# A change to a kernel

A Trainium2 kernel in raw Bass. Each change is traced through the code before it is run; then its result is given, and at the end why.

## The inputs

From the reference program:

~~~python
D_MODEL = 1024
BATCH = 1
SEQ = 1024
DEPTH = 1
DEC_BATCH = 1
DEC_SEQ = 1024
PAST_LEN = 128
MIX_W = D_MODEL
POOL_W = MIX_W // 2
N_POOL = 4
POOL_GROUP = POOL_W // N_POOL
POOL_WINDOWS = (2, 4, 8, 16)
HEAD_DIM = 64
N_HEADS = (MIX_W - POOL_W) // HEAD_DIM
N_KV = 2
GROUP = N_HEADS // N_KV
Q_W = N_HEADS * HEAD_DIM
KV_W = N_KV * HEAD_DIM
IN_W = POOL_W + Q_W + 2 * KV_W
AX_DIM = HEAD_DIM // 2
ROPE_THETA = 10000.0
GRID_W = 64
Q_BLOCK = 128
D_FF = ((8 * D_MODEL // 3 + 255) // 256) * 256
PLE_DIM = 256
EPS = 1e-6
kernel_name = "hybrid_pool_gqa_axial_encoder"
_drawn_inputs = setup_inputs
def setup_inputs(seed: int = 0) -> dict:
    key = jax.random.key(seed)
    ks = jax.random.split(key, 24)
    f32 = jnp.float32
    def nrm(k, shape, scale):
        return jax.random.normal(k, shape, f32) * scale
    def gain(k, shape):
        return 1.0 + 0.05 * jax.random.normal(k, shape, f32)
    return {
        "x_prompt": nrm(ks[0], (BATCH, SEQ, D_MODEL), 1.0),
        "x_sample": nrm(ks[1], (DEC_BATCH, DEC_SEQ, D_MODEL), 1.0),
        "p_prompt": nrm(ks[2], (DEPTH, BATCH, SEQ, PLE_DIM), 1.0),
        "p_sample": nrm(ks[3], (DEPTH, DEC_BATCH, DEC_SEQ, PLE_DIM), 1.0),
        "ln_mix_pre": gain(ks[4], (DEPTH, D_MODEL)),
        "ln_mix_post": gain(ks[5], (DEPTH, D_MODEL)),
        "w_in": nrm(ks[6], (DEPTH, D_MODEL, IN_W), D_MODEL ** -0.5),
        "pool_w": nrm(ks[7], (DEPTH, N_POOL, POOL_GROUP, POOL_GROUP), POOL_GROUP ** -0.5),
        "pool_scale": gain(ks[8], (DEPTH, POOL_W)),
        "q_norm": gain(ks[9], (DEPTH, HEAD_DIM)),
        "k_norm": gain(ks[10], (DEPTH, HEAD_DIM)),
        "w_out": nrm(ks[11], (DEPTH, MIX_W, D_MODEL), MIX_W ** -0.5),
        "ln_ffn_pre": gain(ks[12], (DEPTH, D_MODEL)),
        "ln_ffn_post": gain(ks[13], (DEPTH, D_MODEL)),
        "w_gate": nrm(ks[14], (DEPTH, D_MODEL, D_FF), D_MODEL ** -0.5),
        "w_up": nrm(ks[15], (DEPTH, D_MODEL, D_FF), D_MODEL ** -0.5),
        "w_down": nrm(ks[16], (DEPTH, D_FF, D_MODEL), D_FF ** -0.5),
        "w_ple_proj": nrm(ks[17], (DEPTH, PLE_DIM, D_MODEL), PLE_DIM ** -0.5),
        "w_ple_gate": nrm(ks[18], (DEPTH, D_MODEL, D_MODEL), D_MODEL ** -0.5),
        "b_ple_gate": nrm(ks[19], (DEPTH, D_MODEL), 0.02),
    }
def setup_inputs(seed=0):
    import zlib
    import numpy as np
    out = dict(_drawn_inputs(seed))
    spreads = {}
    factors = {'q_norm': 8.0, 'k_norm': 8.0, 'b_ple_gate': 29.053}
    for name, (base, spread) in spreads.items():
        noise = np.random.default_rng([zlib.crc32(name.encode()), seed]).standard_normal(out[name].shape)
        drawn = base * np.exp(spread * noise) if base else spread * noise
        out[name] = __import__('jax').numpy.asarray(drawn.astype(out[name].dtype))
    for name, factor in factors.items():
        out[name] = (out[name] * factor).astype(out[name].dtype)
    return out
~~~

## The kernel

This version passes the check below. Parts that the changes do not touch are left out, as marked.

~~~python
import itertools
from collections import namedtuple
from contextlib import ExitStack
import numpy as np
import concourse.bass as bass
from concourse import mybir
F32 = mybir.dt.float32
F32R = mybir.dt.float32r
BF16 = mybir.dt.bfloat16
ALU = mybir.AluOpType
ACT = mybir.ActivationFunctionType
AX = mybir.AxisListType
# ... lines 13 to 15 left out
NSEQ = 2
# ... lines 17 to 23 left out
NH = 8
# ... lines 25 to 109 left out
    last = NSEQ * NH - 1
# ... lines 111 to 118 left out
def encoder_layer(nc, x, xt, p, ident_d, cos_d, sin_d, edge_d, g_mix_pre, g_mix_post, w_in, pool_w,
# ... lines 120 to 131 left out
    with top:
# ... lines 133 to 149 left out
        def alone(e):
            e.sem_inc(waited[e], 1)
        def stage_end(e):
# ... lines 153 to 155 left out
            alone(e)
# ... lines 157 to 159 left out
        one = ExitStack()
# ... lines 161 to 200 left out
        scales = sb(s_c, "scales", [P, 512])
# ... lines 202 to 208 left out
        atb = sb(s_c, "atb", [P, 2, 512])
# ... lines 210 to 244 left out
        two = ExitStack()
# ... lines 246 to 294 left out
        S = {n: sem(n) for n in (
# ... lines 296 to 301 left out
            "o_out", "misc_done", "misc_free", "qh_ready", "o_added", "m_ready", "xd_in0", "xd_in1",
# ... lines 303 to 313 left out
        later = {**{f"op_in{i}": (f"strip_in{i}", 32) for i in range(NP)}, "fhi_out0": ("strip_in7", 32),
# ... lines 315 to 317 left out
                 "scales_in": ("x_root", NSEQ * NT), "scales_made": ("k_sums", NSEQ * NT),
                 "o_scaled": ("q_sums", NSEQ * NT),
# ... lines 320 to 327 left out
        def on(name):
            return S[later[name][0]]
        def at_least(name, n):
            return on(name), later[name][1] + n
# ... lines 332 to 365 left out
        def own_rows(hc):
            return slice(HD, P) if hc // 2 % 2 else slice(0, HD)
# ... lines 368 to 373 left out
        def _(sp):
# ... lines 375 to 396 left out
            const(rope_c[:], cos_d)
            const(rope_s[:], sin_d)
            const(edge[:], edge_d.partition_broadcast(P))
            const(gqk[:, 0, :], q_norm.partition_broadcast(P))
            const(gqk[:, 1, :], k_norm.partition_broadcast(P))
            const(pscale[:], pool_scale)
            const(gpost2[:], g_ffn_post)
            const(bgate[:], b_pgate)
            def second_out(n):
                t, b = n - NT, n % 2
                sp.wait_ge(S["u_stored"], n + 1)
                sp.dma_start(u_d[:, :, t * P:(t + 1) * P], ubuf[:, b]).then_inc(S[f"u_st{b}"], 16)
                sp.wait_ge(S["q_rope"], n + 1)
                sp.dma_start(q_d[t], qbuf[:, b].rearrange("p h d -> p (h d)")).then_inc(S[f"q_st{b}"], 16)
            sp.wait_ge(S["x_sum"], 1)
            rows_in(1)
            for n in range(2, NSEQ * NT):
                sp.wait_ge(S["ht_split"], n - 1)
                turned_in(n)
                sp.wait_ge(S["x_sum"], n)
                rows_in(n)
                if n - 5 >= NT:
                    second_out(n - 5)
            for n in range(NSEQ * NT - 5, NSEQ * NT):
                second_out(n)
            stage_end(sp)
            for b in range(2):
                sp.wait_ge(S[f"u_st{b}"], 16 * (NT // 2))
                sp.wait_ge(S[f"q_st{b}"], 16 * (NT // 2))
            for k in range(6):
                out_strip(k)
            def scales_through(hc):
                sp.wait_ge(*at_least("scales_made", hc + 1))
                sp.dma_start(r_d[hc], recip[:, hc % 2]).then_inc(on("scales_out"), 16)
            def scales_in(hc):
                sp.wait_ge(*at_least("scales_out", 16 * (hc + 1)))
                sp.wait_ge(*at_least("o_scaled", hc))
                sp.dma_start(scales[own_rows(hc)], r_d[hc].rearrange("p t -> (p t)").partition_broadcast(HD))\
                    .then_inc(on("scales_in"), 16)
            def cross(hc):
                sp.wait_ge(S["o_out"], hc + 1)
                sp.wait_ge(S["o_added"], hc)
                sp.dma_start(crossed[own_rows(hc)], ot[other_rows(hc)]).then_inc(on("crossed_in"), 16)
            def attended_out(hc):
                h, half = divmod(hc, 2)
                sp.wait_ge(*at_least("o_scaled", hc + 1))
                sp.dma_start(c_d[h // NH, own_rows(hc), KG + h % NH // 2, half * 512:(half + 1) * 512],
                             atb[own_rows(hc), half]).then_inc(on(f"at_out{half}"), 16)
            def pooled_out(job):
                s, (k, half) = job // NH, divmod(job % NH, 2)
                sp.wait_ge(S["misc_free"], MISC[("pool", job)] + 1)
                sp.dma_start(c_d[s, :, k, half * 512:(half + 1) * 512], plb[:, half]).then_inc(on(f"pl_out{half}"), 16)
            def mixed_in(n):
                s, t = n // NT, TILES[n % NT]
                sp.dma_start(ctraw(n).rearrange("p (k n) -> p k n", n=P), c_d[s, :, :, t * P:(t + 1) * P])\
# ... lines 452 to 461 stand in the diff
                if h % 2 and 3 <= h < NH + 3:
                    m = (h - 3) // 2
                    sp.wait_ge(S["qh_ready"], 2 * (h - 1))
                    sp.dma_start(heads[:, :, 2 * m:2 * m + 2, :].rearrange("p t h d -> p t (h d)"),
                                 q_d[:, :, 2 * m * HD:(2 * m + 2) * HD].rearrange("t p n -> p t n"))\
                        .then_inc(on("q_back"), 16)
                block_out(2 * h)
                if h % 2 and h < NH:
                    sp.wait_ge(S["m_ready"], h + 1)
                    sp.dma_start(chan[:, h // 2, PAD:PAD + SEQ], u_d[:, h // 2, :]).then_inc(on("chan_in"), 16)
                pooled_out(h)
                if h == NH + 4:
                    for half in range(2):
                        sp.wait_ge(*at_least(f"at_out{half}", 16 * NH))
                        sp.wait_ge(*at_least(f"pl_out{half}", 16 * NH // 2))
                    sp.wait_ge(S["strip_split"], KT + 2)
                    mixed_in(0)
                    mixed_in(1)
            for k in range(6, KT):
# ... lines 481 to 486 stand in the diff
                sp.dma_start(xs_d[:, n % 2, :], x[n // NT * NT + TILES[n % NT]]).then_inc(S[f"xd_in{n % 2}"], 16)
            attended_out(last - 1)
            sp.dma_start(gpost[:], g_mix_post.partition_broadcast(P)).then_inc(S["gains_in"], 16)
            for half in range(2):
                sp.wait_ge(*at_least(f"pl_out{half}", 16 * NSEQ * NH // 2))
            sp.dma_start(gffn[:], g_ffn_pre).then_inc(S["gains_in"], 16)
# ... lines 493 to 499 stand in the diff
                sp.dma_start(x1t_d[c, :, :, o:o + P], x1t[:]).then_inc(S["x1_stored"], 16)
            def store_rows(pair):
                s, o, b = pair // (NT // 2), pair % (NT // 2) * P, pair % 2
                sp.wait_ge(S["h2_out"], 2 * pair + 2)
                for m, rows in ((0, h2a[:, b, 0:KG]), (5, h2a[:, b, KG:KT]), (3, h2b[:, b, KG:KT])):
                    sp.dma_start(h2f_d[s, :, m, :, o:o + P], rows).then_inc(S[f"h2_st{b}"], 16)
            def store_forms(pair, which):
                s, o, b = pair // (NT // 2), pair % (NT // 2) * P, pair % 2
                for w in which:
                    sp.wait_ge(S["h2_forms"], 4 * pair + w + 1)
                    m, form = ((4, 2), (1, 0), (2, 1), (6, 3))[w]
                    sp.dma_start(h2f_d[s, :, m, :, o:o + P], forms[:, b, form]).then_inc(S[f"h2_st{b}"], 16)
            def weights_in(u, m):
                if u.n:
                    before = 2 * u.n + m - 3
                    if before >= 0:
                        sp.wait_ge(S["w_split"], NP * (before // 2) + (NP if before % 2 else 3))
                landed = S[f"raw_w{half_at(u, m)}"]
                for nh in range(2):
                    if u.down:
                        r0, c0 = (NJ * m + DPART0[u.seq][u.part]) * P, (KG * nh + 2 * u.q) * P
                        sp.dma_start(down_view(u, m)[:, nh, 0:u.nk].rearrange("p k x n -> p k (x n)"),
                                     w_down[r0:r0 + u.nk * P, c0:c0 + 2 * P].rearrange("(k p) n -> p k n", p=P))\
                            .then_inc(landed, 16)
                    else:
                        c0 = (u.j + NJ * nh) * P
                        for x, w in enumerate((w_gate, w_up)):
                            sp.dma_start(gate_view(u, m)[:, nh, x],
                                         w[m * KG * P:(m + 1) * KG * P, c0:c0 + P]
                                         .rearrange("(k p) n -> p k n", p=P)).then_inc(landed, 16)
            def stage_in(use, src):
                kind, n = USES[max(use - 3, POST_SQ - 1)]
                if kind == "piece":
                    sp.wait_ge(S["stg_free"], PIECES[max(use - 2, POST_SQ)])
                else:
                    sp.wait_ge(S["x2_out"], 16 * (n + 1))
                dst = stg[:, use % 3, 0:src.shape[1] * src.shape[2]]
                sp.dma_start(dst.rearrange("p (k n) -> p k n", n=src.shape[2]), src)\
                    .then_inc(S[f"stg_in{use % 3}"], 16)
            def fill_in(f, i):
                s, part = divmod(f, 5)
                if part:
                    k0, nk = DPART0[s][part - 1], DPART[s][part - 1]
                    sp.wait_ge(S["step_done"], NP * (FIRST_OF[f] - 1) + i + 1)
                    sp.dma_start(reg[:, 0:nk, i].rearrange("p k e n -> p k (e n)").bitcast(F32),
                                 fff_d[s, :, FORM[i], k0:k0 + nk].rearrange("p k e n -> p k (e n)"))\
                        .then_inc(on(f"op_in{i}"), 16)
                    return
                for n in range(len(fill_pieces(f))):
                    piece_in(f, i * len(fill_pieces(f)) + n)
            def piece_in(f, q):
                i, n = divmod(q, len(fill_pieces(f)))
                k, size = fill_pieces(f)[n]
                if q >= FILL_SLOTS:
# ... lines 554 to 556 left out
                elif f:
                    sp.wait_ge(*at_least(f"fhi_out{q - 3}", hi_landed(q - 3, HI_USES * NG)))
# ... lines 559 to 561 left out
                sp.dma_start(fill_slot(q).rearrange("p (k n) -> p k n", n=CH), h2f_d[f // 5, :, FORM[i], k:k + size, :])\
                    .then_inc(on(f"fs_in{q % FILL_SLOTS}"), 16)
            def forms_landed(f):
# ... lines 565 to 569 left out
                for k in range(3):
                    sp.wait_ge(*at_least(f"fhi_out{k}", hi_landed(k, HI_USES * (NG * s + pairs))))
            def ff_rows(u, at, forms, e):
                return fff_d[u.seq, :, at:at + forms, u.j, e, :]
            def hi_out(u, r):
# ... lines 575 to 582 left out
                sp.dma_start(ff_rows(u, at, forms, e), src.bitcast(F32)).then_inc(on(f"fhi_out{slot}"), 16)
# ... lines 584 to 590 left out
            def ahead_in(n, src):
                use = PLE_USE + n
                if n < 3:
                    sp.wait_ge(*at_least(f"fhi_out{n}", hi_landed(n, HI_USES * NG * NSEQ)))
# ... lines 595 to 613 left out
            def proj_in(m):
# ... lines 615 to 617 left out
                else:
                    sp.wait_ge(*at_least("ps_split", m - 1))
                sp.dma_start(praw[:, m % 2].rearrange("p (k n) -> p k n", n=P),
                             w_proj[:, n * P:(n + 1) * P].rearrange("(k p) n -> p k n", p=P))\
                    .then_inc(on(f"pr_in{m % 2}"), 16)
# ... lines 623 to 648 left out
            for n in range(NSEQ * NT):
                sp.wait_ge(S["c_split"], min(n + 2, NSEQ * NT))
                if n == 4:
                    for half in range(2):
                        sp.wait_ge(*at_least(f"at_out{half}", 16 * NSEQ * NH))
# ... lines 654 to 799 left out
            alone(sp)
        @block.gpsimd
        def _(pool):
            step = Signal(S["step_g"])
            def go(ins):
                step.by(ins)
                pool.wait_ge(step.sem, step.value)
                alone(pool)
            nc.gpsimd.memset(chan[:], 0.0).then_inc(S["pads_set"], 1)
            stage_end(pool)
            def windows(job):
                grp, hf = job % NH // 2, job % 2
                u = chan[:, grp, :]
                t0 = hf * 512
                w = WINDOWS[grp]
                if job >= NH:
                    pool.wait_ge(*at_least("chan_in", 16 * (grp + 1)))
                    alone(pool)
                lo, hi = 8, 520
                reach = []
                for lev in range(grp, -1, -1):
                    reach.insert(0, (lo, hi))
                    d = 2 ** lev // 2 if lev else 0
                    lo, hi = lo - d, hi + d
                for lev in range(grp + 1):
                    a, b = reach[lev]
                    out = win_s[:, lev % 2, a:b]
                    if lev == 0:
                        go(nc.gpsimd.tensor_tensor(out, u[:, t0 + a - 1:t0 + b - 1],
                                                   u[:, t0 + a:t0 + b], ALU.add))
                    else:
                        d = 2 ** lev // 2
                        prev = win_s[:, (lev - 1) % 2, :]
                        go(nc.gpsimd.tensor_tensor(out, prev[:, a - d:b - d], prev[:, a + d:b + d],
                                                   ALU.add))
                s = win_s[:, grp % 2, :]
                m = win_s[:, (grp + 1) % 2, :]
                at = 8 if hf == 0 else 512
                go(nc.gpsimd.tensor_tensor(s[:, at:at + PAD], s[:, at:at + PAD],
                                           edge[:, grp, hf, :], ALU.mult))
                go(nc.gpsimd.tensor_scalar(s[:, 8:520], s[:, 8:520], 1.0 / w, None, ALU.mult))
                go(nc.gpsimd.tensor_tensor(m[:, 8:520], s[:, 8:520],
                                           u[:, PAD + t0:PAD + t0 + 512], ALU.subtract))
                if job >= 1:
                    pool.wait_ge(S["misc_done"], MISC[("pool", job - 1)] + 1)
                    alone(pool)
                go(nc.gpsimd.tensor_copy(mt_hl[:, 0, :], m[:, 8:520]))
                nc.gpsimd.tensor_tensor(mt_hl[:, 1, :], m[:, 8:520], mt_hl[:, 0, :].bitcast(F32),
                                        ALU.subtract).then_inc(S["m_ready"], 1)
            def add_parts(hc):
                half, rows = hc % 2, own_rows(hc)
                pool.wait_ge(S["qh_ready"], min(2 * (hc // 2 + 3), 2 * NSEQ * NH))
                alone(pool)
                if hc % 2:
                    pool.wait_ge(S["m_ready"], min(hc // 2 + 2, NSEQ * NH))
                    alone(pool)
                pool.wait_ge(*at_least("crossed_in", 16 * (hc + 1)))
                alone(pool)
                pool.wait_ge(*at_least(f"at_out{half}", 16 * (hc // 2)))
# ... lines 859 to 864 stand in the diff
                    pool.wait_ge(*at_least("q_back", 16 * (h % NH // 2 + 1)))
                    alone(pool)
                pool.wait_ge(S["misc_done"], MISC[("q", h - 1, half if h > 1 else 1)] + 1)
                alone(pool)
                rows = heads[:, 4 * half:4 * half + 4, h % NH, :]
                go(nc.gpsimd.tensor_copy(qh[:, half, :, 0, :].bitcast(F32R), rows))
                nc.gpsimd.tensor_tensor(qh[:, half, :, 1, :], rows, qh[:, half, :, 0, :],
                                        ALU.subtract).then_inc(S["qh_ready"], 1)
            for h in range(NSEQ * NH):
                for half in range(2):
                    if h + 1 < NSEQ * NH:
                        q_split(h + 1, half)
                if h:
                    add_parts(2 * h - 2)
                windows(h)
                if h:
                    add_parts(2 * h - 1)
            add_parts(2 * NSEQ * NH - 2)
            stage_end(pool)
            add_parts(2 * NSEQ * NH - 1)
            def sums(u, which):
                n = u.n
                s0, s1 = sum_block(u, 0), sum_block(u, 1)
                if which == 0:
                    pool.wait_ge(*half_landed(u, 0))
                    if n:
                        pool.wait_ge(S["w_split"], NP * (n - 1) + 4)
                    ins = nc.gpsimd.tensor_tensor(s0, raw_block(u, 0, 0), raw_block(u, 1, 0), ALU.subtract)
                elif which == 1:
                    pool.wait_ge(*half_landed(u, 1))
                    if n:
                        pool.wait_ge(S["w_split"], NP * (n - 1) + 6)
                    pool.wait_ge(S["w_sums"], 4 * n + 1)
                    ins = nc.gpsimd.tensor_tensor(s1, raw_block(u, 1, 1), s0, ALU.subtract)
                elif which == 2:
                    ins = nc.gpsimd.tensor_tensor(raw_block(u, 1, 0), raw_block(u, 1, 0), raw_block(u, 1, 1),
                                                  ALU.add)
                else:
                    pool.wait_ge(S["w_split"], NP * n + 2)
                    ins = nc.gpsimd.tensor_tensor(s1, raw_block(u, 0, 1), s1, ALU.subtract)
                ins.then_inc(S["w_sums"], 1)
            def forms_of(u, which):
                n = NG * u.seq + u.j
                if which == 0:
                    pool.wait_ge(S["ff_done"], 4 * n + 3)
                    ins = nc.gpsimd.tensor_tensor(ev[:, 1, 1], ev[:, 1, 0], ev[:, 2, 0], ALU.subtract)
                elif which == 1:
                    pool.wait_ge(S["t_done"], 4 * n + 1)
                    ins = nc.gpsimd.tensor_tensor(ev[:, 2, 0], ev[:, 2, 0], g11[:], ALU.subtract)
                elif which == 2:
                    pool.wait_ge(S["t_done"], 4 * n + 2)
                    ins = nc.gpsimd.tensor_tensor(ev[:, 2, 1], ev[:, 1, 0], ev[:, 2, 0], ALU.subtract)
                else:
                    pool.wait_ge(S["ff_done"], 4 * n + 4)
                    pool.wait_ge(S["t_done"], 4 * n + 3)
                    ins = nc.gpsimd.tensor_tensor(ev[:, 0, 1], ev[:, 0, 0], ev[:, 2, 1], ALU.subtract)
# ... lines 921 to 925 left out
            def forms_made(pair):
# ... lines 927 to 929 left out
                alone(pool)
                pool.wait_ge(S["h2_out"], 2 * pair + 2)
                alone(pool)
# ... lines 933 to 935 left out
                alone(pool)
                nc.gpsimd.tensor_tensor(made[:, 1], hi[:, KG:KT], made[:, 0], ALU.subtract).then_inc(S["h2_forms"], 1)
                pool.wait_ge(S["h2_forms"], 4 * pair + 3)
                alone(pool)
                nc.gpsimd.tensor_tensor(made[:, 3], lo[:, KG:KT], made[:, 1], ALU.subtract).then_inc(S["h2_forms"], 1)
            pool.wait_ge(S["gains_in"], 32)
            alone(pool)
            for half in range(2):
                pool.wait_ge(*at_least(f"at_out{half}", 16 * NSEQ * NH))
                alone(pool)
                pool.wait_ge(*at_least(f"pl_out{half}", 16 * NSEQ * NH // 2))
                alone(pool)
            for n in range(NSEQ * NT):
                pool.wait_ge(S["x1_out"], n + 1)
                pool.wait_ge(S["h2_out"], n)
                nc.gpsimd.tensor_tensor(xg[:], x1t[:], gffn[:].unsqueeze(2).to_broadcast([P, KT, P]), ALU.mult)\
# ... lines 952 to 954 left out
                if n == 9:
                    pool.wait_ge(S["strip_split"], 2 * KT)
                    alone(pool)
# ... lines 958 to 988 left out
        def _(pe):
# ... lines 990 to 1161 left out
            def product(u, i, between=None):
                st, chain = NP * u.n + i, CHAIN[i]
                pe.wait_ge(S["w_split"], st + 1)
                if FIRST_OF[u.fill] == u.n:
                    if u.down:
                        pe.wait_ge(*at_least(f"op_in{i}", 16 * (4 * u.seq + u.part + 1)))
# ... lines 1168 to 1217 left out
            def embed_tile(m):
                pe.wait_ge(S["pp_split"], m // KT + 1)
                pe.wait_ge(*at_least("ps_split", m + 1))
# ... lines 1221 to 1266 left out
        def _(act):
# ... lines 1268 to 1379 left out
            def o_out(hc):
                act.wait_ge(S["pv_done"], hc + 1)
                if hc >= 1:
                    act.wait_ge(*at_least("crossed_in", 16 * hc))
                    act.wait_ge(S["o_added"], hc)
                copy(ot[:], ps[:, 6, :]).then_inc(S["o_out"], 1)
            def pooled(job):
                half, k = job % 2, job % NH // 2
                misc_wait(("pool", job))
                act.wait_ge(*at_least(f"pl_out{half}", 16 * (job // 2)))
# ... lines 1390 to 1393 left out
            def concat_hi(n):
                act.wait_ge(*at_least(f"ct_in{n % 2}", 16 * (n // 2 + 1)))
# ... lines 1396 to 1457 left out
            def fill_hi(f, i):
# ... lines 1459 to 1470 left out
                for n, (k, size) in enumerate(fill_pieces(f)):
                    q = i * len(fill_pieces(f)) + n
                    act.wait_ge(*at_least(f"fs_in{q % FILL_SLOTS}", fill_landed(f, q)))
# ... lines 1474 to 1489 left out
            def ff_hi(u, r):
# ... lines 1491 to 1493 left out
                act.wait_ge(*at_least(f"fhi_out{slot}", hi_landed(slot, use)))
# ... lines 1495 to 1592 left out
            def proj_hi(m):
# ... lines 1594 to 1597 left out
                act.wait_ge(*at_least(f"pr_in{m % 2}", 16 * (m // 2 + 1)))
                copy(psp[:, m % 2, 0], praw[:, m % 2]).then_inc(on("ps_hi"), 1)
# ... lines 1600 to 1651 left out
        def _(dve):
# ... lines 1653 to 1661 left out
            def head_sums(src, h, done):
                a = tmp_a[:, 0:h, :]
                go(V.tensor_tensor(a, src, src, ALU.mult))
                V.tensor_reduce(small[:, 6:6 + h], a, AX.X, ALU.add).then_inc(done, 1)
            def head_norm_rope(src, h, gain, t, out, rooted, n):
# ... lines 1667 to 1669 left out
                go(V.tensor_tensor(src, src, r.unsqueeze(2).to_broadcast([P, h, HD]), ALU.mult))
                go(V.tensor_tensor(src, src, gqk[:, gain:gain + 1, :].to_broadcast([P, h, HD]), ALU.mult))
                two = lambda ap: ap.rearrange("p h (d e) -> p h d e", e=2)
                row = lambda tb: tb[:, t:t + 1, :].unsqueeze(3).to_broadcast([P, h, HD // 2, 2])
                V.tensor_tensor(two(a), two(src), row(rope_c), ALU.mult)
                go(V.tensor_tensor(two(b), two(src), row(rope_s), ALU.mult))
# ... lines 1676 to 1685 left out
            def strip(k):
                dve.wait_ge(S["strip_hi"], k + 1)
                V.scalar_tensor_tensor(out=win[:, 1, k, :], in0=strip_place(k),
                                       scalar=gin[:, k:k + 1], in1=f(win[:, 0, k, :]),
                                       op0=ALU.mult, op1=ALU.subtract).then_inc(S["strip_split"], 1)
            def v_lo(n):
                dve.wait_ge(S["k_raw"], n + 1)
                V.scalar_tensor_tensor(
                    out=values[:, n, :, 1, :], in0=ps[:, (4, 0)[n % 2], KV_W:2 * KV_W].rearrange("p (k d) -> p k d", k=NKV),
                    scalar=small[:, 2 + n % 2:3 + n % 2], in1=f(values[:, n, :, 0, :]),
                    op0=ALU.mult, op1=ALU.subtract).then_inc(S["v_split"], 1)
            def k_rows(n, ropes):
                dve.wait_ge(S["q_rope"], ropes)
                head_sums(ktok[:], NKV, S["k_sums"])
                go(head_norm_rope(ktok[:], NKV, 1, n % NT, ktok[:], S["k_root"], n))
                dve.wait_ge(S["k_turned"], n)
                wide = ktok[:].unsqueeze(2).to_broadcast([P, NKV, 2, HD])
                go(V.tensor_copy(kstack[:, :, 0:2, :].bitcast(F32R), wide))
                V.tensor_tensor(kstack[:, :, 2:4, :], wide, kstack[:, :, 0:2, :], ALU.subtract)\
                    .then_inc(S["k_stack"], 1)
            def q_sum(n):
                dve.wait_ge(S["q_out"], n + 1)
                head_sums(qtok[:], NH, S["q_sums"])
            def q_rows(n):
                t, b = n % NT, n % 2
                out = heads[:, t]
                if n >= NT:
                    dve.wait_ge(S[f"q_st{b}"], 16 * (t // 2))
                    out = qbuf[:, b]
                head_norm_rope(qtok[:], NH, 0, t, out, S["q_root"], n).then_inc(S["q_rope"], 1)
            turned_lo(0)
            for cols, made, split in ((slice(POOL_W + Q_W, IN_W), "early_hi", "early_lo"),
                                      (slice(0, POOL_W + Q_W), "strip_hi", "strip_split")):
                dve.wait_ge(S[made], 1)
                V.scalar_tensor_tensor(out=win[:, 1, 0, cols], in0=strips[:, 0, cols], scalar=gin[:, 0:1],
                                       in1=f(win[:, 0, 0, cols]), op0=ALU.mult, op1=ALU.subtract)\
                    .then_inc(S[split], 1)
            turned_lo(1)
            for k in range(1, KT):
                strip(k)
            dve.wait_ge(S["early_hi"], 2)
            V.tensor_tensor(poolw[:, 1].rearrange("p g n -> p (g n)"),
                            qtok[:].rearrange("p h d -> p (h d)"),
                            f(poolw[:, 0]).rearrange("p g n -> p (g n)"), ALU.subtract).then_inc(S["early_lo"], 1)
            norm(0)
            dve.wait_ge(consts_in, 16 * NCONST)
            turned_lo(2)
            for n in range(NSEQ * NT - 1):
                v_lo(n)
                k_rows(n, n)
                norm(n + 1)
                q_sum(n)
                if 0 < n < NSEQ * NT - 2:
                    turned_lo(n + 2)
                q_rows(n)
            n = NSEQ * NT - 1
            q_sum(n)
            q_rows(n)
            v_lo(n)
            k_rows(n, n + 1)
            stage_end(dve)
            def row_max(s):
                dve.wait_ge(S["score_done"], s + 1)
                V.tensor_reduce(negmax[:, s:s + 1], pair(2 * (s % 2)), AX.X, ALU.max, negate=True)\
                    .then_inc(S["max_done"], 1)
            def row_scales(hc):
# ... lines 1752 to 1764 stand in the diff
                V.tensor_tensor(qh[:, half, :, 1, :], rows, qh[:, half, :, 0, :], ALU.subtract)\
                    .then_inc(S["qh_ready"], 1)
            def out_strip(k):
                dve.wait_ge(S["strip_hi"], KT + k + 1)
                V.tensor_tensor(w_out_at(k, 1), out_place(k), f(w_out_at(k, 0)),
                                ALU.subtract).then_inc(S["strip_split"], 1)
            def concat_lo(n):
                dve.wait_ge(S["c_hi"], n + 1)
                V.tensor_tensor(ct[n % 2][:, 1].rearrange("p k n -> p (k n)"), ctraw(n),
                                f(ct[n % 2][:, 0]).rearrange("p k n -> p (k n)"), ALU.subtract)\
                    .then_inc(S["c_split"], 1)
            row_max(0)
            row_max(1)
            for s in range(NSTEP):
                h, u = s // NT, s % NT
                if s + 2 < NSTEP:
                    row_max(s + 2)
                for half in range(2):
                    dve.wait_ge(S["p_hi"], 2 * s + half + 1)
                    at = (slice(None), (s // 4) % 2, slice(None), slice(4 * half, 4 * half + 4),
                          slice((u % 4) * P, (u % 4 + 1) * P))
                    V.tensor_tensor(pt[at][:, 1], ps[:, 4 + half, :].rearrange("p (k n) -> p k n", k=4),
# ... lines 1787 to 1794 stand in the diff
            concat_lo(0)
            dve.wait_ge(S["qh_ready"], 2 * NSEQ * NH)
            out_strip(2)
            stage_end(dve)
            def post_a(n):
                dve.wait_ge(S["m_root"], n + 1)
                go(V.reciprocal(small[:, 6:7], small[:, 4:5]))
                if n == 0:
                    dve.wait_ge(S["gains_in"], 32)
                dve.wait_ge(S["x1_ready"], n)
                V.scalar_tensor_tensor(out=mixn[:], in0=pair(1 + 2 * (n % 2)), scalar=small[:, 6:7],
                                       in1=gpost[:], op0=ALU.mult, op1=ALU.mult)\
                    .then_inc(S["mix_read"], 1)
                dve.wait_ge(S[f"xd_in{n % 2}"], (n // 2 + 1) * 16)
                dve.wait_ge(S["x1_turned"], n)
                dve.wait_ge(S["x1_root"], n)
                dve.wait_ge(S["mix_read"], n + 1)
                V.tensor_tensor(x1[:], mixn[:], xs_d[:, n % 2, :], ALU.add).then_inc(S["x1_ready"], 1)
            def post_b(n):
                dve.wait_ge(S["x1_root"], n + 1)
                go(V.reciprocal(small[:, 7:8], small[:, 5:6]))
                dve.wait_ge(S["h2_turned"], n)
                V.tensor_copy(rows_r[:], small[:, 7:8].to_broadcast([P, P])).then_inc(S["x1_scale"], 1)
            def h2_out(n):
                dve.wait_ge(S["h2_ready"], n + 1)
                dve.wait_ge(S["h2_turned"], n + 1)
                b = n // 2 % 2
# ... lines 1822 to 1828 stand in the diff
                dve.wait_ge(*at_least(f"pl_out{half}", 16 * NSEQ * NH // 2))
            def weights_lo(st):
                u, i = UNITS[st // NP], st % NP
                dve.wait_ge(S["w_hi"], st + 1)
                V.tensor_tensor(ring_block(u, st, 1), weight_source(u, i), f(ring_block(u, st, 0)),
                                ALU.subtract).then_inc(S["w_split"], 1)
            def fill_lo(fill, i, part=slice(None)):
                pieces = fill_pieces(fill)
                for n, (k, size) in tuple(enumerate(pieces))[part]:
                    dve.wait_ge(S["op_hi"], FILL_PIECE[fill] + i * len(pieces) + n + 1)
                    go(V.tensor_tensor(reg[:, k:k + size, i, 1, :],
                                       fill_slot(i * len(pieces) + n).rearrange("p (k n) -> p k n", n=CH),
                                       f(reg[:, k:k + size, i, 0, :]), ALU.subtract))
                    dve.sem_inc(S["stg_free"], 1)
                if n == len(pieces) - 1:
                    dve.sem_inc(S["op_split"], 1)
            flat = lambda ap: ap.rearrange("p x n -> p (x n)")
            def g_tile(u):
                dve.wait_ge(S["a_mid"], u.n + 1)
                dve.wait_ge(S["step_done"], NP * u.n + 2)
                V.tensor_tensor(flat(ev[:, 0]), flat(ev[:, 0]), pair(2), ALU.add).then_inc(S["b_sum"], 1)
            def c22_middle(u):
                dve.wait_ge(S["step_done"], NP * u.n + 3)
                dve.wait_ge(S["b_sum"], u.n + 1)
                base, out = ev[:, 0], ev[:, 1]
                if u.down:
                    out = acc[:, acc_at(u, 0)]
                    if u.part:
                        dve.wait_ge(S["acc_sum"], POOL_ADDS[u.n] + 1)
                        base = out
                    if u.part == LASTP:
                        out = ev[:, 1]
                if not u.down or u.part == LASTP:
                    dve.wait_ge(S["ev_out1"], 16 * EV_OUT[1][u.n])
                    dve.wait_ge(S["t_done"], 4 * NG * (u.seq + 1) if u.down else 4 * (NG * u.seq + u.j))
                V.tensor_tensor(flat(out), flat(base), pair(4), ALU.add).then_inc(S["c_mid"], 1)
            def c22_end(u):
                dve.wait_ge(S["step_done"], NP * u.n + 4)
                dve.wait_ge(S["c_mid"], u.n + 1)
                t = acc[:, acc_at(u, 0)] if u.down and u.part < LASTP else ev[:, 1]
                V.tensor_tensor(flat(t), flat(t), pair(6), ALU.add).then_inc(S["d_sum"], 1)
            def c11_end(u):
                dve.wait_ge(S["step_done"], NP * u.n + 5)
                t = acc[:, acc_at(u, 1)]
                out = t
                if u.part == LASTP:
                    out = ev[:, 2]
                    dve.wait_ge(S["ev_out2"], 16 * EV_OUT[2][u.n])
                dve.wait_ge(S["a_end"], u.n)
                V.tensor_tensor(flat(out), flat(t), pair(0), ALU.add).then_inc(S["a_end"], 1)
            def c12_end(u):
                dve.wait_ge(S["step_done"], NP * u.n + 6)
                if not u.down:
                    base, out = ev[:, 0], ev[:, 2]
                    dve.wait_ge(S["ev_out2"], 16 * EV_OUT[2][u.n])
# ... lines 1884 to 1906 left out
            def gated(u, which):
                n = NG * u.seq + u.j
                dve.wait_ge(S["silu"], 4 * n + which + 1)
                if which == 0:
                    V.tensor_tensor(g11[:], g11[:], ps[:, 1, :], ALU.mult).then_inc(S["ff_done"], 1)
                    dve.wait_ge(S["ff_done"], 4 * n + 1)
                    dve.sem_inc(S["a_end"], 1)
                else:
                    t = ev[:, (1, 2, 0)[which - 1]]
                    V.tensor_tensor(t[:, 0], t[:, 0], t[:, 1], ALU.mult).then_inc(S["ff_done"], 1)
            def ff_lo(u, r):
# ... lines 1918 to 1927 left out
                out = src.bitcast(F32R)
                if r == 3:
                    use = HI_USES * n + 4
                    dve.wait_ge(*at_least(f"fhi_out{use % 3}", hi_landed(use % 3, use)))
                    dve.wait_ge(S["f_lo"], 4 * n + 2)
                    out = flat(fhi[:, use % 3])
                V.tensor_tensor(out, src, f(flat(fhi[:, slot])), ALU.subtract).then_inc(S["f_lo"], 1)
            def sum_halves(t, out):
                go(V.tensor_copy(out[:, 0], sumsq[:, t * CH:(t + 1) * CH]))
                V.tensor_tensor(out[:, 1], sumsq[:, t * CH:(t + 1) * CH], f(out[:, 0]), ALU.subtract)\
                    .then_inc(S["sum_split"], 1)
            def tile_lo(m):
                dve.wait_ge(S["g_hi"], m + 1)
                src = xw[:, (PLE_USE + m) % 3] if m < 2 else graw[:, m % 2]
                V.tensor_tensor(gsp[:, m % 2, 1], src, f(gsp[:, m % 2, 0]), ALU.subtract).then_inc(S["g_split"], 1)
                if m < 2:
                    dve.wait_ge(S["g_split"], m + 1)
                    dve.sem_inc(S["stg_free"], 1)
            def row_lo(k):
                use = PLE_USE + 2 + k
                dve.wait_ge(S["x2_hi"], k + 1)
                V.tensor_tensor(x2_half(0, k, 1), xw[:, use % 3], f(x2_half(0, k, 0)), ALU.subtract)\
                    .then_inc(S["x2_split"], 1)
                dve.wait_ge(S["x2_split"], k + 1)
                dve.sem_inc(S["stg_free"], 1)
            def norm_step(u, i):
                if 1 <= u.j <= 4 and (u.j, i) != (1, 0) and i in (0, 2, 4):
                    n = 3 * (u.j - 1) + i // 2 - 1
                    if n < KT:
                        use = POST_SQ + n
                        dve.wait_ge(S["f_sq"], n + 1)
                        if n == 0:
                            go(V.tensor_copy(sumsq[:], stg[:, use % 3, :]))
                        else:
                            go(V.tensor_tensor(sumsq[:], sumsq[:], stg[:, use % 3, :], ALU.add))
                        dve.sem_inc(S["stg_free"], 1)
                if u.j == 4 and i in (1, 4):
                    if i == 4:
                        dve.wait_ge(S["sum_done"], 1)
                    sum_halves(i == 4, sumhl)
                if u.j == 5 and 1 <= i <= 4:
                    dve.wait_ge(S["sum_root"], 1)
                    r = rnorm[:, (i - 1) * 256:i * 256]
                    go(V.reciprocal(r, r))
                if 6 <= u.j <= 9 and i in (1, 4):
                    n = 2 * (u.j - 6) + (i == 4)
                    use = POST_X2 + 2 * n
                    dve.wait_ge(S[f"stg_in{use % 3}"], staged(use))
                    t = stg[:, use % 3, :]
                    V.scalar_tensor_tensor(out=t, in0=t, scalar=gpost2[:, n:n + 1], in1=rnorm[:],
                                           op0=ALU.mult, op1=ALU.mult).then_inc(S["x2_scaled"], 1)
            for n in range(NSEQ * NT):
                if n >= 3:
                    h2_out(n - 3)
                if n:
# ... lines 1983 to 1990 stand in the diff
                    weights_lo(0)
                    weights_lo(1)
                if n == NSEQ * NT - 3:
                    weights_lo(2)
            h2_out(NSEQ * NT - 3)
            fill_lo(0, 0)
            fill_lo(0, 1, slice(0, 1))
            post_a(NSEQ * NT - 1)
            fill_lo(0, 1, slice(1, 2))
            h2_out(NSEQ * NT - 2)
            post_b(NSEQ * NT - 1)
            fill_lo(0, 2)
            h2_out(NSEQ * NT - 1)
            weights_lo(3)
            fill_lo(0, 3)
            for st in range(NST + 1):
                u, i = UNITS[min(max(st, 0) // NP, NU - 1)], st % NP
                inside = 0 <= st < NST
                before = UNITS[st // NP - 1] if st > 0 and i == 0 else None
                if before:
                    c21_end(before)
                if inside and i == 2:
                    g_tile(u)
                if inside and i == 3:
                    c22_middle(u)
                if inside and i == 4:
                    c22_end(u)
                if inside and i == 5 and u.down and u.part:
                    c11_end(u)
                if inside and i == 6:
                    c12_end(u)
                if 2 <= st < NST - 2:
                    weights_lo(st + 2)
                if before and not before.down:
                    gated(before, 3)
                    ff_lo(before, 0)
                    ff_lo(before, 1)
                if inside and u.n and i == 1 and not UNITS[u.n - 1].down:
                    ff_lo(UNITS[u.n - 1], 2)
                    ff_lo(UNITS[u.n - 1], 3)
                if inside and not u.down and i == 5:
                    gated(u, 0)
                    gated(u, 1)
                if inside and not u.down and i == 6:
                    gated(u, 2)
                if inside and not u.down and u.seq == 1:
                    norm_step(u, i)
                for fill in (0, 5):
                    m = st + (4 if fill else 2) - NP * FIRST_OF[fill]
                    if (0 if fill else 4) <= m < NP:
                        fill_lo(fill, m)
                if inside and u.n == NU - 6 and i in (4, 6):
                    tile_lo(i // 2 - 2)
                if inside and u.n == NU - 2 and i in (1, 3, 5):
                    row_lo(i // 2)
                if inside and u.n == NU - 1 and i >= 2:
                    row_lo(i + 1)
            def proj_lo(m):
                dve.wait_ge(*at_least("ps_hi", m + 1))
                V.tensor_tensor(psp[:, m % 2, 1], praw[:, m % 2], f(psp[:, m % 2, 0]), ALU.subtract)\
                    .then_inc(on("ps_split"), 1)
# ... lines 2052 to 2060 left out
            def y_sum(m):
# ... lines 2062 to 2071 left out
                rows = xr[:, n % 2] if s == 0 else fb[:, n]
                halves = (slice(0, SEQ),) if m < 2 * KT - 1 else (slice(0, CH), slice(CH, SEQ))
                for h, cols in enumerate(halves):
                    t = sig[:, m % 2, cols]
                    dve.wait_ge(S["sig_done"], m + h + 1)
                    V.tensor_tensor(t, t, pair(4 + 2 * (m % 2))[:, cols], ALU.mult).then_inc(S["prod_done"], 1)
                    dve.wait_ge(S["prod_done"], m + h + 1)
                    V.tensor_tensor(yout[:, m % 2, cols], t, rows[:, cols], ALU.add).then_inc(S["y_ready"], 1)
            proj_lo(0)
            tokens_lo(0)
            for m in range(2 * KT):
# ... lines 2083 to 2111 left out
                if m in (4, 5):
                    for k in range(4 * (m - 4), 4 * (m - 4) + 4):
                        V.scalar_tensor_tensor(out=fb[:, k], in0=fb[:, k], scalar=gpost2[:, k:k + 1], in1=rnorm[:],
                                               op0=ALU.mult, op1=ALU.mult).then_inc(S["x2_scaled"], 1)
# ... lines 2116 to 2136 left out
def kernel(x_prompt, x_sample, p_prompt, p_sample, ln_mix_pre, ln_mix_post, w_in, pool_w, pool_scale,
# ... lines 2138 to 2143 left out
    rows = lambda a, b, n: np.concatenate([np.asarray(a).reshape(NT, P, n), np.asarray(b).reshape(NT, P, n)])
    by_features = lambda a: np.asarray(a).reshape(-1, P).T
    arrays = {
        "x": rows(x_prompt, x_sample, D),
        "xt": rows(x_prompt, x_sample, D).reshape(NSEQ * NT, P, KT, P).transpose(0, 3, 2, 1),
# ... lines 2149 to 2162 left out
~~~

## The check

Each version is built for the chip and then run in the instruction-level simulator with its race detector on. The run must end, and the outputs must be finite and agree with the reference within bounds. A version can fail by a data race, a semaphore race, a deadlock, NaN or inf, wrong values, a read of memory that it has not written, or a refusal by the build. The simulator fills memory that was never written with NaN and refuses most reads of bytes that still belong to an earlier tile.

## Change 1, to the kernel above

~~~diff
--- before.py
+++ after.py
@@ -452,10 +452,10 @@
                     .then_inc(on(f"ct_in{n % 2}"), 16)
             def block_out(hc):
                 scales_through(hc)
+                scales_in(hc)
                 cross(hc)
                 if hc:
                     attended_out(hc - 1)
-                scales_in(hc)
             for h in range(NSEQ * NH):
                 if h:
                     block_out(2 * h - 1)
@@ -481,6 +481,7 @@
                 out_strip(k)
             last = 2 * NSEQ * NH - 1
             scales_through(last)
+            scales_in(last)
             cross(last)
             stage_end(sp)
             def residual_rows(n):
@@ -493,7 +494,6 @@
             residual_rows(0)
             residual_rows(1)
             mixed_in(2)
-            scales_in(last)
             def store(n):
                 c, o = 2 * (n // NT) + TILES[n % NT] // 4, (TILES[n % NT] % 4) * P
                 sp.wait_ge(S["x1_out"], n + 1)
@@ -859,6 +859,13 @@
                 alone(pool)
                 nc.gpsimd.tensor_tensor(atb[rows, half], ot[rows], crossed[rows], ALU.add).then_inc(S["o_added"], 1)
                 pool.wait_ge(S["o_added"], hc + 1)
+                alone(pool)
+                pool.wait_ge(*at_least("scales_in", 16 * (hc + 1)))
+                alone(pool)
+                t = atb[rows, half].rearrange("p (t n) -> p t n", t=4)
+                nc.gpsimd.tensor_tensor(t, t, scales[rows].rearrange("p (n t) -> p t n", t=4), ALU.mult)\
+                    .then_inc(on("o_scaled"), 1)
+                pool.wait_ge(*at_least("o_scaled", hc + 1))
                 alone(pool)
             def q_split(h, half):
                 if h >= NH:
@@ -1752,13 +1759,6 @@
                 dve.wait_ge(S["exp_done"], 4 * hc + 4)
                 dve.wait_ge(*at_least("scales_out", 16 * max(hc - 1, 0)))
                 V.reciprocal(recip[:, hc % 2], rowsum[:, 4 * hc:4 * hc + 4]).then_inc(on("scales_made"), 1)
-            def o_scale(hc):
-                rows = own_rows(hc)
-                dve.wait_ge(S["o_added"], hc + 1)
-                dve.wait_ge(*at_least("scales_in", 16 * (hc + 1)))
-                t = atb[rows, hc % 2].rearrange("p (t n) -> p t n", t=4)
-                V.tensor_tensor(t, t, scales[rows].rearrange("p (n t) -> p t n", t=4), ALU.mult)\
-                    .then_inc(on("o_scaled"), 1)
             for half in range(2):
                 rows = heads[:, 4 * half:4 * half + 4, 0, :]
                 go(V.tensor_copy(qh[:, half, :, 0, :].bitcast(F32R), rows))
@@ -1787,8 +1787,6 @@
                                     f(pt[at][:, 0]), ALU.subtract).then_inc(S["p_split"], 1)
                 if s % 4 == 0 and s >= 4:
                     row_scales(s // 4 - 1)
-                if s % 4 == 3 and s >= 11:
-                    o_scale((s - 11) // 4)
                 if u == 5 and NH + 2 <= h < NH + 4:
                     out_strip(h - NH - 2)
             row_scales(2 * NSEQ * NH - 1)
@@ -1822,7 +1820,6 @@
                 dve.wait_ge(S[f"h2_st{b}"], 16 * NP * (n // 4))
                 at = (h2a, h2b)[n % 2][:, b]
                 V.tensor_tensor(at, xg[:], ps[:, 7:8, 0:P].to_broadcast([P, KT, P]), ALU.mult).then_inc(S["h2_out"], 1)
-            o_scale(2 * NSEQ * NH - 2)
             for k in range(3, KT):
                 out_strip(k)
             for half in range(2):
@@ -1983,8 +1980,6 @@
                     post_a(n - 1)
                 if n + 1 < NSEQ * NT:
                     concat_lo(n + 1)
-                if n == 0:
-                    o_scale(2 * NSEQ * NH - 1)
                 if n:
                     post_b(n - 1)
                 if n == NSEQ * NT - 4:
~~~

### Trace

1. The hunks in order.
   - SP `block_out`: `scales_in(hc)` moves from the end to before `cross(hc)`. It touches `scales`, `r_d`, and the semaphores `scales_out`, `o_scaled`, `scales_in`.
   - SP end of stage: `scales_in(last)`, hc = 31, is added before `cross(last)` and `stage_end(sp)`.
   - SP next stage: the old `scales_in(last)` after `mixed_in(2)` goes.
   - Pool `add_parts`: it gains a wait on `scales_in`, an in-place multiply of `atb[rows, half]` by `scales[rows]`, an increment of `o_scaled`, and a wait on it.
   - DVE: `o_scale` is removed, with its waits on `o_added` and `scales_in`.
   - DVE: three calls go: in the step loop (`s >= 11`), for hc = 30 before `out_strip(3..7)`, and for hc = 31 at n == 0 of the post loop.

2. Operands of the new multiply. `t` is 64 partitions of `atb` viewed as `p (t n) -> p t n`, shape [64, 4, 128]. `scales[rows]` is [64, 512] viewed as `p (n t) -> p t n`, also [64, 4, 128], with an inner step of 4 elements. Both lie in SBUF on the same rows, so the GpSimd bar on PSUM, stated on the Trainium skill's PSUM page, is not touched. Pool already runs `tensor_tensor` with `ALU.mult` on the edge factors. The expression is the one that DVE ran. No allocation changes, so there is no space question.

3. Who writes `scales` before the read? `scales_in(hc)` writes `scales[own_rows(hc)]`; the multiply waits `at_least("scales_in", 16 * (hc + 1))`.
   - hc = 0: base `x_root` 16, wait for 32, met only by the DMA of hc 0 in full.
   - hc = 17: wait for 16 + 288.
   - hc = 31: wait for 16 + 512.
   
   Could two of these DMAs be in flight and mix their partial counts? `scales_in(hc)` waits `o_scaled` 16 + hc, reached only after the multiply of hc - 1, which had waited for the whole of `scales_in(hc - 1)`. One is in flight at a time. The Trainium skill's DMA page warns against exactly that sharing, and it does not occur.

4. Is `scales` overwritten too early? Rows for hc = 0, 1 are 0:64, for 2, 3 they are 64:128. `scales_in(1)` rewrites rows 0:64 and waits `o_scaled` ≥ 17, the completion of the multiply of hc 0. `scales_in(31)` waits for 47, the multiply of hc 30, which Pool runs before its own `stage_end`. Closed.

5. Is `atb` safe? The add waits `at_out{half}` ≥ 16 * (hc // 2) above its base: for hc = 2 that is the store of hc 0, for hc = 31 the store of hc 29, issued in `block_out(30)`. Between add and multiply stands `pool.wait_ge(S["o_added"], hc + 1)`. This matters because the GPSIMD page of the Trainium skill says consecutive Pool instructions are no barrier between cores. The store `attended_out(hc)` waits `o_scaled` hc + 1, now the Pool multiply. After `o_added`, ACT may refill `ot` and SP may refill `crossed`, but the multiply reads neither. Closed.

6. Does moving `scales_in` before `cross` close a cycle? The requirement of `scales_in(hc)` is `scales_out` for the DMA just issued and the multiply of hc - 1.
   - hc = 0: 16 + 0 is already met by the 16 `q_sums` increments of stage one; `scales_through(0)` precedes it. Then `cross(0)` gives `crossed_in` 16.
   - Pool at h = 1: `q_split(2, ·)`, `add_parts(0)`, `windows(1)`, `add_parts(1)`.
   - SP at h = 1: `block_out(1)` needs the multiply of hc 0, whose `scales_in` and `cross` were issued at h = 0. `block_out(2)` needs the multiply of hc 1, whose inputs came from `block_out(1)`.
   - Middle, h = 9: `block_out(18)` needs `add_parts(17)`, behind `windows(9)`. That needs `chan_in` 16, issued at h = 1, and misc work of job 8.
   
   `cross(hc)` already needed `o_added` hc, hence the add of hc - 1 behind the same `windows`, so SP gains only the short multiply as a new dependence.

7. Can DVE be held and so hold PE? `row_scales(hc)` waits for `scales_out` of hc - 2, thus SP past `block_out(hc - 3)`. At hc = 10 that is step s = 44, needing `block_out(7)` done, hence the multiply of hc 6 and the DMA of hc 7. The add of hc 6 was needed there before by `cross(7)`; the multiply's factors for hc 6 depend on `row_scales(6)`, run at s = 28. No return edge to s = 44. Previously DVE had to run `o_scale(6)` at s = 35, so the new chain asks less of DVE.

8. The last trips. `add_parts(30)` needs `crossed_in` and `scales_in` of hc 30, both from h = 15, and `at_out0` 16 * 15, from `attended_out(28)` in `block_out(29)`. Then SP runs `scales_in(31)` and `cross(31)`, and its `stage_end`. Pool runs `add_parts(31)` after its own `stage_end`, with `scales_in` 16 * 32 and `crossed_in` 16 * 32 already issued. `attended_out(30)` on SP, after the stage, needs 47, met. No engine waits on an unissued DMA here.

9. Is `o_scaled`, on `q_sums`, fit for a new incrementing engine? DVE raises it 16 times in stage one with `head_sums`, then Pool from 17 on. Pool's first raise follows its `stage_end` and its `crossed_in` and `qh_ready` waits, the latter involving DVE's stage-two work. The stage-one values cannot be met by Pool increments. The body of `stage_end` is left out. Every new wait has its `alone(pool)`.

10. What ordering left with the removed DVE waits? At n == 0 DVE had waited `o_added` 32 and `scales_in` for hc 31, before `post_a(0)` at n = 1 writes `mixn` and `x1`. Could those lie on bytes of `scales`, `ot` or `crossed`, which Pool may still read in `add_parts(31)`? `gains_in` 32 orders `attended_out(30)` but not `add_parts(31)`. The addresses are left out. Pool itself finishes `add_parts(31)` before it writes `xg`, and `h2_out` follows Pool's `h2_ready`. No printed line places `mixn` or `x1` on those buffers; the doubt stays small and unproved.

11. Forecast. Values are the same product in the same order, the DMA hand-offs are one at a time, and no cycle shows. The riskiest new access is the Pool read of `scales[rows]`, closed by `pool.wait_ge(*at_least("scales_in", 16 * (hc + 1)))` and, against the next write, by the `o_scaled` wait in `scales_in`. The remaining risk is a data race through reused memory after the lost DVE waits. The version is expected to pass.

Verdict before the run: it passes the check (chance of passing: 77 in 100).

### Result

The version passed the check. It also gave the right result on a Trainium2 chip.

## Why change 1 passed

A near version failed with a data race:

~~~text
RaceCondition: Serialization hazard (Pool instruction with Q7 core 0 reading SBUF partitions 64-79 then Pool instruction with Q7 core 4 reading SBUF partitions 64-79): the earlier instruction is Pool instruction #36 and engine Pool is only synchronized with Pool instructions through #35 when the current instruction issues; two Q7 cores both reading, or both writing, the same 16 SBUF partitions at the same time can corrupt data and hang the Pool engine (seen on trn2 hardware). Make the Pool engine wait for the earlier instruction's completion before it issues the current one.
Earlier instruction:
[cut]
~~~

From that version to this one:

~~~diff
--- before.py
+++ after.py
@@ -866,4 +866,6 @@
                 nc.gpsimd.tensor_tensor(t, t, scales[rows].rearrange("p (n t) -> p t n", t=4), ALU.mult)\
                     .then_inc(on("o_scaled"), 1)
+                pool.wait_ge(*at_least("o_scaled", hc + 1))
+                alone(pool)
             def q_split(h, half):
                 if h >= NH:
~~~

The place most easily broken is the end of `add_parts`, where the new multiply becomes Pool's last instruction. For hc = 2 `own_rows` gives partitions 64 to 127, so Q7 core 0 serves 64-79. The next Pool instruction is the first `tensor_tensor` of `windows(2)`, which reads `chan[:, grp, :]` from partition 0, so core 4 serves 64-79. For job 2 no wait precedes it inside `windows`.

The line that keeps them apart is `pool.wait_ge(*at_least("o_scaled", hc + 1))` after the multiply, with `alone(pool)`. The near version differs by just those two lines, and its message names core 0 and then core 4 reading partitions 64-79, with Pool not synchronized with #36. The pair is likely the multiply of hc 2 and that `windows` add: hc 0 and 1 start at partition 0, and the message's list is cut.

The rule comes from the message: two Q7 cores both reading, or both writing, the same 16 partitions need a wait for completion. In the passing kernel the wait on `o_added` ended `add_parts`; here it only precedes the multiply.

The other hand-offs hold: `scales_in` 16 * (hc + 1) orders the read of `scales`, and `scales_in(hc)` waits `o_scaled` before it overwrites.

The trace in hindsight. The forecast was right, but no step tests the added line that decides the near version. Steps 3 to 5 settle the data hand-offs and step 6 the cycle; their counts recompute correctly.

Step 5 is false in "This matters because": the add and the multiply use the same `rows`, so both start at the same partition and the same core serves each partition. The core hazard lies after the multiply, where `windows` or `q_split` starts at partition 0. Step 9 notes only that each wait has its `alone(pool)`, and step 11 names other lines as the closing ones.

Step 10 rested on left-out addresses; the pass settles its race doubt for the checker, as it does step 9's about the left-out body of `stage_end`. The chip run gave the right result.

To carry over. When an instruction is added at the end of a Pool sequence whose operands start at partition 64, check that Pool waits for its completion before the next Pool instruction that starts at partition 0 and reaches past partition 64, since different Q7 cores then serve the same 16 partitions and must not both read, or both write, them at the same time.
